# A change to a kernel

A Trainium2 kernel in raw Bass. Each change is traced through the code before it is run; then its result is given, and at the end why.

## The inputs

From the reference program:

~~~python
D_MODEL = 1024
BATCH = 1
SEQ = 256
DEPTH = 1
DEC_BATCH = 1
DEC_SEQ = 512
PAST_LEN = 128
GRID_W = 64
MIX_WIDTH = D_MODEL
NA_HEADS = 8
NA_HEAD_DIM = 64
NA_WIDTH = NA_HEADS * NA_HEAD_DIM
NA_ROWS = 8
NA_COLS = 16
RET_HEADS = 4
RET_HEAD_DIM = 128
RET_WIDTH = RET_HEADS * RET_HEAD_DIM
RET_CHUNK = 128
ROPE_BASE = 10000.0
IN_COLS = 3 * NA_WIDTH + 4 * RET_WIDTH
PEER_HEADS = 8
PEER_QDIM = 256
PEER_HALF = PEER_QDIM // 2
N_KEYS = 128
N_EXPERTS = N_KEYS * N_KEYS
PEER_TOPK = 16
PEER_BLOCK = 128
EPS = 1e-6
kernel_name = 'hymba_na_retnet_peer_encoder'
_drawn_inputs = setup_inputs
def setup_inputs(seed: int = 0) -> dict:
    key = jax.random.key(seed)
    ks = jax.random.split(key, 16)
    f32 = jnp.float32
    base = 1.0 - 2.0 ** (-5.0 - jnp.arange(RET_HEADS, dtype=f32))
    logit = jnp.log(base) - jnp.log1p(-base)
    return {
        'x_prompt': jax.random.normal(ks[0], (BATCH, SEQ, D_MODEL), f32),
        'x_sample': jax.random.normal(ks[1], (DEC_BATCH, DEC_SEQ, D_MODEL), f32),
        'norm1_g': 1.0 + 0.02 * jax.random.normal(ks[2], (DEPTH, D_MODEL), f32),
        'w_in': jax.random.normal(ks[3], (DEPTH, D_MODEL, IN_COLS), f32) * D_MODEL ** -0.5,
        'na_rpb': 0.1 * jax.random.normal(ks[4], (DEPTH, NA_HEADS, 2 * NA_ROWS - 1, 2 * NA_COLS - 1), f32),
        'ret_decay_fwd': logit[None, :] + 0.1 * jax.random.normal(ks[5], (DEPTH, RET_HEADS), f32),
        'ret_decay_bwd': logit[None, :] + 0.1 * jax.random.normal(ks[6], (DEPTH, RET_HEADS), f32),
        'ret_norm_g': 1.0 + 0.02 * jax.random.normal(ks[7], (DEPTH, RET_WIDTH), f32),
        'w_out': jax.random.normal(ks[8], (DEPTH, MIX_WIDTH, D_MODEL), f32) * MIX_WIDTH ** -0.5,
        'norm2_g': 1.0 + 0.02 * jax.random.normal(ks[9], (DEPTH, D_MODEL), f32),
        'peer_w_q': jax.random.normal(ks[10], (DEPTH, D_MODEL, PEER_HEADS * PEER_QDIM), f32) * D_MODEL ** -0.5,
        'peer_sub_keys': jax.random.normal(ks[11], (DEPTH, PEER_HEADS, 2, N_KEYS, PEER_HALF), f32) * PEER_HALF ** -0.5,
        'peer_u': jax.random.normal(ks[12], (DEPTH, N_EXPERTS, D_MODEL), f32) * D_MODEL ** -0.5,
        'peer_v': 0.5 * jax.random.normal(ks[13], (DEPTH, N_EXPERTS, D_MODEL), f32),
        'final_g': 1.0 + 0.02 * jax.random.normal(ks[14], (D_MODEL,), f32),
    }
def setup_inputs(seed=0):
    import zlib
    import numpy as np
    out = dict(_drawn_inputs(seed))
    spreads = {}
    factors = {}
    for name, (base, spread) in spreads.items():
        noise = np.random.default_rng([zlib.crc32(name.encode()), seed]).standard_normal(out[name].shape)
        drawn = base * np.exp(spread * noise) if base else spread * noise
        out[name] = __import__('jax').numpy.asarray(drawn.astype(out[name].dtype))
    for name, factor in factors.items():
        out[name] = (out[name] * factor).astype(out[name].dtype)
    return out
~~~

## The kernel

This version passes the check below. Parts that the changes do not touch are left out, as marked.

~~~python
import math
from contextlib import ExitStack
import concourse.bass as bass
import numpy as np
from concourse import mybir
F32 = mybir.dt.float32
F32R = mybir.dt.float32r
U32 = mybir.dt.uint32
ALU = mybir.AluOpType
ACT = mybir.ActivationFunctionType
AX = mybir.AxisListType
P = 128
D_MODEL = 1024
SEQ, DEC_SEQ = 256, 512
NT = (SEQ + DEC_SEQ) // P
TOK = NT * P
HALF = TOK // 2
TPH = NT // 2
# ... lines 19 to 23 left out
PEER_HEADS, TOPK, N_KEYS = 8, 16, 128
# ... lines 25 to 32 left out
HOT = 4
UNITS = NA_HEADS * NT
FIRST_TILE, TILES = (0, 2), (2, 4)
SPARSE = 3
DENSE = range(SPARSE, NT)
STEPS = 2 * N_KEYS
GATES_AT = {SPARSE: 184, SPARSE + 1: 209, SPARSE + 2: 234}
GATE_ROWS = 16
TURN_AT = {SPARSE: 161, SPARSE + 1: 171, SPARSE + 2: 179}
EXP_AT = {0: 25, 1: 46, 2: 140, 3: 152, 4: 164, 5: 174}
PARTS = 8
SLOTS = 5
CHUNK = 8
VISITS = SPARSE * P
NORM_AT = 64
# ... lines 48 to 53 stand in the diff
class Steps:
    def __init__(self, eng, sem):
        self.eng, self.sem, self.n = eng, sem, 0
    def add(self, ins):
        ins.then_inc(self.sem, 1)
        self.n += 1
    def settle(self):
        self.eng.wait_ge(self.sem, self.n)
def encoder_program(nc, a):
    KB = 1024
    base0 = -(-nc.sbuf_base // 32) * 32
    ctx = ExitStack()
    with ctx:
        def sb(name, at, shape, dt=F32):
            n = int(np.prod(shape[1:])) * 4
            assert base0 + at + n <= nc.sbuf_usable_end, (name, at, n)
            return nc.alloc_sbuf_tensor_at(name, shape, dt, offset=base0 + at)
# ... lines 71 to 74 left out
        at = 48 * KB
        small = {}
        for name, cols in (("ident", 128), ("iota", 128), ("g1", KD), ("g2", KD), ("dec_f", 4), ("dec_b", 4),
                           ("lg", 8), ("lgt", 40), ("ssq", 3 * NT), ("ms", 3 * NT), ("rms", 3 * NT),
                           ("rstd", 3 * NT), ("mx", UNITS), ("nmx", UNITS), ("psum_", UNITS), ("prec", UNITS),
                           ("winmask", GRID_W), ("ptok", 2)):
            small[name] = sb(name, at, [P, cols])
            at += -(-cols * 4 // 32) * 32
        s = small
        A0 = -(-at // 256) * 256
        assert A0 <= 52 * KB
        mix = sb("mix", A0, [P, 4, D_MODEL])
        x2 = sb("x2", A0, [P, 4, D_MODEL])
        raw = sb("raw", A0 + 16 * KB, [P, RING, 1024])
        sp_hi = sb("sp_hi", A0 + 32 * KB, [P, RING, 1024], F32R)
        sp_lo = sb("sp_lo", A0 + 48 * KB, [P, RING, 1024], F32R)
        R0 = A0 + 64 * KB
# ... lines 92 to 96 left out
        W0 = R0 + 32 * KB
        h_tile = sb("h_tile", W0, [P, 2, D_MODEL])
        junk = sb("junk", W0 + 8 * KB, [P, D_MODEL])
        band = sb("band", W0 + 12 * KB, [P, 2, BAND_ROWS, GRID_W])
        na_sc = sb("na_sc", W0 + 19 * KB, [P, 2, 512])
        na_p = sb("na_p", W0 + 23 * KB, [P, 2, 512])
        na_pt = sb("na_pt", W0 + 27 * KB, [P, 2, 512])
        att = sb("att", W0, [P, 2, 4, 512])
        rot_sin = sb("rot_sin", W0, [P, 2, 512])
        rot_cos = sb("rot_cos", W0 + 4 * KB, [P, 2, 512])
        dmat = sb("dmat", W0 + 16 * KB, [P, 2, DIFF])
        diff = sb("diff", W0 + 23 * KB, [P, DIFF])
        cos = sb("cos", W0 + 26 * KB + 512, [P, 512])
        sin = sb("sin", W0 + 28 * KB + 512, [P, 512])
        back0 = sb("back0", W0 + 8 * KB, [P, DIFF])
        back = sb("back", W0 + 26 * KB + 512, [P, DIFF])
        ngain = sb("ngain", W0 + 32 * KB + 512, [P, WIDTH])
        perm = sb("perm", W0 + 34 * KB + 512, [P, P])
        stats = sb("stats", W0 + 35 * KB, [P, 4 * RET_HEADS, 6])
        mv = sb("mv", W0 + 35 * KB + 576, [P, 4 * RET_HEADS, 2])
        ret_std = sb("ret_std", W0 + 35 * KB + 768, [P, 4 * RET_HEADS])
        ret_rs = sb("ret_rs", W0 + 35 * KB + 864, [P, 4 * RET_HEADS])
# ... lines 119 to 121 left out
        act_g = [sb("act_g0", R0, [P, 2, 2 * P]), sb("act_g1", A0 + 48 * KB, [P, 2, 4 * P])]
        sc = [sb(f"sc{t}", A0 + at * KB, [P, 16, N_KEYS]) for t, at in enumerate((0, 8, 0, 8, 16, 32))]
        rep = sb("rep", W0, [P, 4, N_KEYS])
        tv = sb("tv", W0 + 2 * KB, [P, 2, 16, TOPK])
        ti = sb("ti", W0 + 4 * KB, [P, 2, 16, TOPK], U32)
        tif = sb("tif", W0 + 6 * KB, [P, 2, 16, TOPK])
        keys_t = sb("keys_t", W0 + 12 * KB, [P, 16, N_KEYS])
        cand = sb("cand", W0 + 20 * KB, [P, PEER_HEADS, 256])
        T0 = W0 + 28 * KB
        bv = sb("bv", T0, [P, PEER_HEADS, TOPK])
        bp = sb("bp", T0 + 512, [P, PEER_HEADS, TOPK], U32)
        pa = sb("pa", T0 + 1024, [P, 2, P], U32)
        paf = sb("paf", T0 + 2048, [P, P])
        pbf = sb("pbf", T0 + 2560, [P, P])
        gexp = sb("gexp", T0 + 3072, [P, 2, PEER_HEADS, TOPK])
        gsum = sb("gsum", T0 + 4096, [P, PEER_HEADS])
# ... lines 138 to 147 stand in the diff
               sb("acc2", A0 + 24 * KB, [P, D_MODEL])]
        acc_odd = sb("acc_odd", V0 + 8 * KB, [P, D_MODEL])
        vidx = sb("vidx", V0 + 12 * KB, [P, SPARSE, P], U32)
        aidx = sb("aidx", V0 + 13 * KB + 512, [P, SPARSE, P], U32)
        sgate = sb("sgate", V0 + 15 * KB, [P, SPARSE, P])
        a_got = sb("a_got", V0 + 16 * KB + 512, [P, SPARSE, P])
        wts = sb("wts", V0 + 18 * KB, [P, SPARSE, P])
        picked = [sb(f"picked{i}", at, [P, D_MODEL])
                  for i, at in enumerate((0, 4 * KB, 8 * KB, 12 * KB, V0 + 19 * KB + 512))]
        v_raw = [sb(f"v_raw{k}", A0 + at * KB, [P, 1024]) for k, at in enumerate((32, 36, 44, 28))]
# ... lines 158 to 165 stand in the diff
        x2d = sb("x2d", 25 * KB, [P, SPARSE, D_MODEL])
        fgain = sb("fgain", 37 * KB, [P, D_MODEL])
        junk2 = sb("junk2", 41 * KB, [P, D_MODEL])
        acts = [nc.dram_tensor(f"acts{q}", (N_KEYS * P * TILES[q] * P, 1), F32, kind="Internal").ap()
# ... lines 170 to 172 left out
        ps = ctx.enter_context(nc.psum_tensor("ps", [P, 8, 512], F32))
        S = {n: sem(n) for n in (
# ... lines 175 to 182 left out
            "tk_chosen", "idx_turned", "idx_ready", "hot_ready", "hot_dist", "hot_a_ready",
            "gate_mm", "gate_evac", "gate_out3", "gate_out4", "fg_in",
# ... lines 185 to 193 left out
        v_in, gate_in, act_in_done = ([S[f"{n}{i}"] for i in range(RING)] for n in ("v_in", "g_in", "act_in"))
# ... lines 195 to 213 left out
        def tile_cols(t):
            return slice(t * P, (t + 1) * P)
# ... lines 216 to 233 left out
        def na_begins(q, n):
            return n // TILES[q] if 0 <= n < NA_HEADS * TILES[q] and n % TILES[q] == 0 else None
        def na_ends(q, n):
            per = TILES[q]
# ... lines 238 to 244 stand in the diff
        def u_split(step):
            return (S["u_lo"], by_pool[step]) if step in by_pool else (S["u_lo_dve"], by_dve[step])
        def u_slot(step):
            return step % RING if step < N_KEYS else 2 + step % 2
# ... lines 249 to 252 left out
        def gate_window(step):
            for t, first in GATES_AT.items():
                if first <= step < first + GATE_ROWS:
                    return t, (32 // GATE_ROWS) * (step - first)
            return None
        block = ctx.enter_context(nc.Block())
        @block.sync
        def _(sp):
# ... lines 261 to 271 left out
            def front_loads(q, first):
                cols = slice(FIRST_TILE[q] * P, (FIRST_TILE[q] + TILES[q]) * P)
                for c in range(first, C_END):
# ... lines 275 to 298 left out
            def store_part(step):
                n = N_KEYS // PARTS
                for t in DENSE[:-1]:
                    part = step - GATES_AT[t] - GATE_ROWS
                    if 0 <= part < PARTS:
                        sp.wait_ge(S["gate_evac"], 32 * (t - SPARSE + 1))
                        sp.dma_start(a["gates"][part * n:part * n + n, :, tile_cols(t)].rearrange("i j t -> j i t"),
# ... lines 306 to 308 left out
            def load_weights(r):
                sp.dma_start(act_in[r % RING][:, :], acts_rows[1][r, :, P:]).then_inc(act_in_done[r % RING], 16)
                sp.dma_start(g_in[r % RING][:, :], a["gates"][r, :, SPARSE * P:(NT - 1) * P]
# ... lines 312 to 336 left out
                load_u(step)
            for step in range(N_KEYS, STEPS):
                sp.wait_ge(*u_split(step))
                if step + 2 < STEPS:
                    load_u(step + 2)
# ... lines 342 to 349 stand in the diff
                sp.wait_ge(S[f"gate_out{t}"], 16 * PARTS)
            for k in range(2):
                sp.wait_ge(act_out[k], 8 * (STEPS - 28))
            for r in range(2):
                load_weights(r)
            sp.dma_start(acc[2][:, :], a["x2_park"][:, 2, :]).then_inc(acc_in[2], 16)
            store_act(STEPS - 1)
            for r in range(N_KEYS):
                if r == 0:
                    sp.wait_ge(S["a_done"], STEPS)
# ... lines 360 to 365 left out
                if r == 8:
                    for k in range(2):
                        sp.wait_ge(act_out[k], 8 * STEPS)
# ... lines 369 to 373 left out
            for t in range(NT):
                sp.wait_ge(S["y_out"], t + 1)
                sp.dma_start(a["y"][t], acc[t][:, :] if t < SPARSE else x2d[:, t - SPARSE, :]).then_inc(S["late_in"], 16)
            sp.wait_ge(S["late_in"], 16 * NT)
        @block.gpsimd
        def _(pool):
            steps = Steps(pool, S["pool_step"])
            steps.add(pool.memset(s["ident"][:, :], 0.0))
            pool.iota(s["iota"][:, :], [[1, P]], base=0, channel_multiplier=0,
                      allow_small_or_imprecise_dtypes=True).then_inc(S["pool_const"], 1)
            pool.iota(s["ptok"][:, :], [[P, 2]], base=0, channel_multiplier=1,
                      allow_small_or_imprecise_dtypes=True).then_inc(S["pool_const"], 1)
            steps.settle()
# ... lines 387 to 392 left out
            def u_part(step):
                pool.wait_ge(S["u_hi"], step + 1)
                k = u_slot(step)
                pool.tensor_tensor(sp_lo[:, k], raw[:, k], sp_hi[:, k].bitcast(F32), ALU.subtract
# ... lines 397 to 405 left out
            def fetch(n, first, end):
                k = n - first
                for m in ((CHUNK + 2 * k, CHUNK + 2 * k + 1) if k < CHUNK else (k + 2 * CHUNK,)):
                    if first + m < end:
                        pick_act(first + m)
# ... lines 411 to 427 left out
            for step in range(N_KEYS, STEPS):
# ... lines 429 to 433 left out
            for k in range(2):
                pool.wait_ge(act_out[k], 8 * STEPS)
# ... lines 436 to 440 left out
        def _(act):
# ... lines 442 to 449 left out
            def squares(q, n, m):
                nt = TILES[q]
                for i in range(m * (nt // 2), (m + 1) * (nt // 2)):
# ... lines 453 to 458 left out
                    col = NT * n + FIRST_TILE[q] + i
                    act.activation(junk[:, :], (mix, x2)[n][:, i, :], ACT.Square,
                                   accum_out=s["ssq"][:, col:col + 1]).then_inc(S["ss_done"], 1)
            def norm_cols(q, n, m):
                first = NT * n + FIRST_TILE[q] + m * (TILES[q] // 2)
                return slice(first, first + TILES[q] // 2)
# ... lines 465 to 468 left out
            def turned_hi(q, n, i, gain):
# ... lines 470 to 473 left out
                for k in range(KD):
                    src = ps[:, 2 + 2 * (tt % 2) + k // 4, tile_cols(k % 4)]
                    last = act.activation(ht_hi[q][:, k, tile_cols(i)], src, ACT.Copy, scale=gain[:, k:k + 1])
                last.then_inc(S["hi_evac"], 1)
            def heads_hi(q, i, k0, ready, done):
                act.wait_ge(*ready)
                last = act.activation(ht_hi[q][:, k0:k0 + 4, tile_cols(i)],
# ... lines 481 to 489 left out
            def front(q):
# ... lines 491 to 505 left out
                for n in range(units + 3):
                    if n < units:
# ... lines 508 to 512 left out
                        act.activation(na_p[:, n % 2, 0:L], na_sc[:, n % 2, 0:L], ACT.Exp, bias=s["nmx"][:, u:u + 1],
# ... lines 514 to 595 left out
            def hot_rows(t, g):
                n = 32 * (t - SPARSE) + g
                if n >= HOT:
                    act.wait_ge(S["gate_mm"], n - HOT + 1)
                act.wait_ge(S["idx_ready"], t - SPARSE + 1)
                for k in range(4):
                    tok = 4 * g + k
# ... lines 603 to 614 stand in the diff
                if r == 2:
                    act.wait_ge(act_out[1], 8 * STEPS)
                if r >= 3:
                    act.wait_ge(S["y_done"], r - 2)
                act.activation(v_hi[r % 3][:, :], v_raw[r % RING][:, :], ACT.Copy).then_inc(S["v_hi"], 1)
            def exponents(step):
                for t, at in EXP_AT.items():
                    if at == step:
# ... lines 623 to 657 left out
                        turned_hi(1, 0, i, s["g1"])
            front(1)
            for step in range(N_KEYS, N_KEYS + 2):
                u_hi(step)
# ... lines 662 to 671 stand in the diff
                    if first == 0 and t > SPARSE:
                        act.wait_ge(S[f"gate_out{t - 1}"], 16 * PARTS)
                    for g in range(first, first + 32 // GATE_ROWS):
                        act.wait_ge(S["gate_mm"], 32 * (t - SPARSE) + g + 1)
                        act.activation(stage[:, :, 4 * g:4 * g + 4],
                                       ps[:, 2 + g % HOT, :].rearrange("p (t i) -> p i t", t=4), ACT.Copy
                                       ).then_inc(S["gate_evac"], 1)
# ... lines 679 to 684 stand in the diff
            v_part(1)
            for r in range(N_KEYS):
                act.wait_ge(S["w_ready"], r + 1)
                if r >= 2:
# ... lines 689 to 692 left out
            for t in range(NT):
# ... lines 694 to 699 left out
                act.activation(junk2[:, :], acc[t][:, :] if t < SPARSE else x2d[:, t - SPARSE, :], ACT.Square,
                               accum_out=s["ssq"][:, 2 * NT + t:2 * NT + t + 1]).then_inc(S["end_ss"], 1)
                if t % 3 == 2:
                    m = t // 3
                    act.wait_ge(S["end_ms"], m + 1)
                    cols = slice(2 * NT + 3 * m, 2 * NT + 3 * m + 3)
                    act.activation(s["rms"][:, cols], s["ms"][:, cols], ACT.Sqrt).then_inc(S["end_rms"], 1)
        @block.tensor
        def _(pe):
            def exact(out, lhs, rhs, start, stop):
                for k, (l, r) in enumerate(((lhs[0], rhs[0]), (lhs[0], rhs[1]), (lhs[1], rhs[0]))):
                    last = pe.matmul(out, l, r, start=start and k == 0, stop=stop and k == 2,
                                     skip_group_check=True)
                return last
            def turn(q, n, i):
# ... lines 715 to 719 left out
                for k in range(KD):
                    last = pe.transpose(ps[:, bank + k // 4, tile_cols(k % 4)], h_tile[:, i % 2, tile_cols(k)],
                                        s["ident"][:, :])
                last.then_inc(S["tr_done"], 1)
            def t_part(q, c, first, end):
                n, w = t_index(c), TILES[q] * P
                sl = slot_of(q, c)
                if first == 0:
# ... lines 728 to 732 left out
                for e in range(first, end):
# ... lines 734 to 736 left out
                    last = pe.matmul(ps[:, n % 2, 0:w], lhs, x, start=e == 0, stop=e == 23, skip_group_check=True)
                if end == 24:
                    last.then_inc(S["t_done"], 1)
            def t_half(q, c, m):
# ... lines 741 to 746 left out
                for e in range(24):
# ... lines 748 to 750 left out
                    last = pe.matmul(ps[:, n % 2, cols], lhs, x, start=e == 0, stop=e == 23, skip_group_check=True)
# ... lines 752 to 769 left out
            def v_chunk(q, c):
                g, cc, sl = v_group(c), c % 4, slot_of(q, c)
                pe.wait_ge(*counted(q, "lo_ready", c + 1))
                for i in range(TILES[q]):
                    for kk in range(2):
                        k, cols = 2 * cc + kk, slice(kk * 512, kk * 512 + 512)
                        last = exact(ps[:, 2 + i, :], (ht_hi[q][:, k, tile_cols(i)], ht_lo[q][:, k, tile_cols(i)]),
# ... lines 777 to 781 left out
            def front(q):
# ... lines 783 to 794 left out
                for n in range(units + 3):
                    if n < units:
# ... lines 797 to 800 left out
                        pe.matmul(ps[:, 2 + n % 2, 0:w], na_qk[part, h // 2, tile_cols(i)],
                                  na_qk[part, 4 + h // 2, 0:w], start=True, stop=True
                                  ).then_inc(S["na_scored"], 1)
                    if 2 <= n <= units + 1:
# ... lines 805 to 808 left out
                        for k in range(nt):
                            last = pe.transpose(ps[:, 4 + u % 2, tile_cols(k)], na_p[:, u % 2, tile_cols(k)],
# ... lines 811 to 815 left out
                    if n >= 3:
# ... lines 817 to 821 left out
                        for k in range(nt):
                            last = pe.matmul(ps[:, 6 + u % 2, 0:NA_DIM], na_pt[:, u % 2, tile_cols(k)],
# ... lines 824 to 839 left out
                def ret_scores(h):
                    pe.wait_ge(*counted(q, "rot_done", 2 * h + 2))
                    for k in range(nt):
# ... lines 843 to 845 left out
                        pe.matmul(ps[:, 2 + n % 4, 0:w], ret_qk[:, 4 + h, tile_cols(k)],
                                  ret_qk[:, h, 0:w], start=True, stop=True).then_inc(S["ret_qk_done"], 1)
                ret_scores(0)
                for h in range(RET_HEADS):
                    if h + 1 < RET_HEADS:
                        ret_scores(h + 1)
                    if h < nt:
# ... lines 853 to 856 left out
                        for k in range(4):
                            last = pe.transpose(ps[:, h % 2, tile_cols(k)], mix[:, h, tile_cols(k)],
# ... lines 859 to 864 left out
                    for i in range(nt):
                        for k in range(nt):
                            last = pe.matmul(ps[:, 6 + h % 2, tile_cols(i)], att[:, h % 2, k, tile_cols(i)],
                                             ret_v[:, k, h * P:(h + 1) * P], start=k == 0, stop=k == nt - 1,
                                             skip_group_check=True)
# ... lines 870 to 875 left out
                for i in range(nt):
# ... lines 877 to 879 left out
                    for k in range(4):
                        last = pe.transpose(ps[:, i % 2, tile_cols(k)], mix[:, i, (4 + k) * P:(5 + k) * P],
# ... lines 882 to 899 left out
            def key_scores(q):
                pe.wait_ge(*counted(q, "t_evac", 32))
                pe.wait_ge(*counted(q, "keys_in", 16))
                for i in range(TILES[q]):
                    t = FIRST_TILE[q] + i
                    for g in range(4):
                        if t:
                            pe.wait_ge(S["evac"], 4 * t + g - 3)
                        for k in range(4):
                            last = pe.matmul(ps[:, 2 + g, tile_cols(k)], q_t[q][:, 4 * g + k, tile_cols(i)],
                                             keys_t[:, 4 * g + k, :], start=True, stop=True, skip_group_check=True)
# ... lines 911 to 918 left out
                    w = slice(k * P, (k + 1) * P)
                    last = exact(ps[:, step % 2, 0:TILES[q] * P], (sp_hi[:, sl, w], sp_lo[:, sl, w]),
                                 (ht_hi[q][:, k, :], ht_lo[q][:, k, :]), k == 0, k == KD - 1)
                if k1 == KD:
                    last.then_inc(S["a_done"], 1)
# ... lines 924 to 939 stand in the diff
                if t > SPARSE:
                    pe.wait_ge(S["idx_ready"], t - SPARSE)
                for k in range(3):
                    last = pe.transpose(ps[:, 6, tile_cols(k)], chosen[:, k, :], s["ident"][:, :])
                last.then_inc(S["idx_turned"], 1)
            def add_experts(r):
# ... lines 946 to 948 left out
                if r == 0:
                    pe.wait_ge(S["gate_evac"], 32 * SPARSE)
                    pe.wait_ge(S["idx_ready"], SPARSE)
                for d in range(SPARSE):
                    w = (w_hi[:, par, tile_cols(d)], w_lo[:, par, tile_cols(d)])
# ... lines 954 to 971 left out
            for step in range(N_KEYS, STEPS):
                for t in DENSE:
                    if TURN_AT[t] == step:
                        turn_choice(t)
                window = gate_window(step)
                if window:
                    t, first = window
                    for g in range(2):
                        gates(t, first + g)
# ... lines 981 to 986 left out
        def _(dve):
            steps = Steps(dve, S["dve_step"])
            def lo(q, c):
                k = slot_of(q, c)
                dve.wait_ge(*counted(q, "hi_ready", c + 1))
                dve.tensor_tensor(sp_lo[:, k], raw[:, k], sp_hi[:, k].bitcast(F32),
                                  ALU.subtract).then_inc(S["lo_ready"], 1)
            def norm_cols(q, n, m):
                first = NT * n + FIRST_TILE[q] + m * (TILES[q] // 2)
                return slice(first, first + TILES[q] // 2)
            def means(q, n, m):
                nt, cols = TILES[q], norm_cols(q, n, m)
                dve.wait_ge(*counted(q, "ss_done", nt * n + (m + 1) * (nt // 2)))
                dve.tensor_scalar(s["ms"][:, cols], s["ssq"][:, cols], 1.0 / D_MODEL, EPS, ALU.mult, ALU.add
                                  ).then_inc(S["ms_ready"], 1)
            def rstd(q, n, m):
# ... lines 1003 to 1005 left out
                steps.settle()
            def normed(q, n, i):
                src, col = ((mix, x2)[n], NT * n + FIRST_TILE[q] + i)
                if i >= 2:
                    dve.wait_ge(*counted(q, "tr_done", 2 * n * TILES[q] + i - 1))
                dve.tensor_scalar(h_tile[:, i % 2], src[:, i, :], s["rstd"][:, col:col + 1], None, ALU.mult
                                  ).then_inc(S["src_ready"], 1)
            def turned_lo(q, n, i, gain):
# ... lines 1014 to 1016 left out
                for k in range(KD):
                    src = ps[:, bank + k // 4, (k % 4) * P:(k % 4 + 1) * P]
                    hi_part = ht_hi[q][:, k, tile_cols(i)].bitcast(F32)
                    dst = ht_lo[q][:, k, tile_cols(i)]
                    last = dve.scalar_tensor_tensor(dst, src, gain[:, k:k + 1], hi_part, ALU.mult, ALU.subtract)
                last.then_inc(S["lo_evac"], 1)
            def heads_lo(q, i, k0, ready, done):
                dve.wait_ge(*ready)
                dve.tensor_tensor(ht_lo[q][:, k0:k0 + 4, tile_cols(i)],
                                  ps[:, i % 2, :].rearrange("p (k n) -> p k n", k=4),
                                  ht_hi[q][:, k0:k0 + 4, tile_cols(i)].bitcast(F32), ALU.subtract).then_inc(done, 1)
            def log_decays():
# ... lines 1029 to 1031 left out
                for k, src in enumerate((s["dec_f"], s["dec_b"])):
                    steps.add(dve.tensor_copy(d[:, 4 * k:4 * k + 4], src[:, :]))
                steps.settle()
                dve.tensor_scalar(y, d, -1.0, None, ALU.mult).then_inc(S["dve_step"], 1)
                steps.n += 1
                steps.settle()
                steps.add(dve.tensor_tensor(y, y, d, ALU.min))
                steps.settle()
# ... lines 1040 to 1042 left out
                steps.settle()
                steps.add(dve.reciprocal(z, z2))
                steps.settle()
                steps.add(dve.tensor_tensor(z, z, y, ALU.mult))
                steps.settle()
                steps.add(dve.tensor_tensor(z2, z, z, ALU.mult))
                steps.add(dve.memset(acc, 2.0 / 19))
                steps.settle()
                for odd in range(17, 0, -2):
                    steps.add(dve.tensor_tensor(acc, acc, z2, ALU.mult))
                    steps.settle()
                    steps.add(dve.tensor_scalar(acc, acc, 2.0 / odd, None, ALU.add))
                    steps.settle()
                steps.add(dve.tensor_tensor(acc, acc, z, ALU.mult))
                steps.add(dve.tensor_scalar(y, d, 0.0, None, ALU.min))
                steps.settle()
                steps.add(dve.tensor_tensor(lg[:, :], y, acc, ALU.subtract))
                steps.settle()
                steps.add(dve.tensor_scalar(lg[:, 4:8], lg[:, 4:8], -1.0, None, ALU.mult))
# ... lines 1062 to 1082 left out
            def front(q):
# ... lines 1084 to 1089 left out
                for n in range(units + 3):
# ... lines 1091 to 1108 left out
                    if n >= 3:
# ... lines 1110 to 1115 left out
                        dve.tensor_scalar(mix[:, i, h * NA_DIM:(h + 1) * NA_DIM], ps[:, 6 + (n - 3) % 2, 0:NA_DIM],
                                          s["prec"][:, u:u + 1], None, ALU.mult).then_inc(S["na_out"], 1)
# ... lines 1118 to 1124 left out
                def rotated(r):
# ... lines 1126 to 1130 left out
                    dve.tensor_tensor(rot_sin[:, r % 2, 0:L], ps[:, r % 2, 0:L], sin[:, 0:L],
                                      ALU.mult).then_inc(S["rot_s"], 1)
# ... lines 1133 to 1200 left out
                steps.settle()
                dve.wait_ge(*counted(q, "ret_copied", RET_HEADS))
                dve.wait_ge(*counted(q, "gate_ready", nt))
                for i in range(nt):
                    for h in range(RET_HEADS):
                        o = mix[:, i, WIDTH + h * P:WIDTH + (h + 1) * P]
                        k = i * RET_HEADS + h
                        last = dve.tensor_scalar(o, o, mv[:, k, 0:1], ret_rs[:, k:k + 1], ALU.subtract, ALU.mult)
                    steps.add(last)
                    steps.settle()
                    dve.tensor_tensor(mix[:, i, WIDTH:], mix[:, i, WIDTH:], ret_gate[:, i], ALU.mult
# ... lines 1212 to 1229 left out
            def best_keys(t):
                sl = t % 2
                for g in range(4):
# ... lines 1233 to 1238 left out
                    steps.settle()
# ... lines 1240 to 1243 left out
                    steps.settle()
# ... lines 1245 to 1247 left out
                    steps.settle()
# ... lines 1249 to 1251 left out
            def best_pairs(t):
# ... lines 1253 to 1255 left out
                steps.add(dve.tensor_tensor(cand[:, :, :].rearrange("p h (x y) -> p h x y", x=TOPK),
                                            v[:, :, 0, :, None].broadcast_to([P, PEER_HEADS, TOPK, TOPK]),
                                            v[:, :, 1, None, :].broadcast_to([P, PEER_HEADS, TOPK, TOPK]),
                                            ALU.add))
                steps.settle()
# ... lines 1261 to 1264 left out
                steps.settle()
# ... lines 1266 to 1270 left out
                steps.settle()
# ... lines 1272 to 1274 left out
                steps.settle()
# ... lines 1276 to 1279 left out
                dve.tensor_tensor(gexp[:, sl], bv[:, :, :], bv[:, :, 0:1].broadcast_to([P, PEER_HEADS, TOPK]),
                                  ALU.subtract).then_inc(S["tk_diff"], 1)
# ... lines 1282 to 1284 left out
                steps.settle()
# ... lines 1286 to 1288 left out
            def ranked(t):
                steps.settle()
                ones = ((one1[t > 1], paf), (one2[t > 1], pbf))
                for one, pos in ones:
                    last = dve.tensor_tensor(one[:, :, :], pos[:, :, None].broadcast_to([P, P, TOPK]),
                                             s["iota"][:, None, 0:TOPK].broadcast_to([P, P, TOPK]), ALU.is_equal)
                steps.add(last)
                steps.settle()
                keys = tif[:, t % 2].rearrange("p (h two) k -> p h two k", two=2)
                for k, (one, pos) in enumerate(ones):
                    o4 = one[:, :, :].rearrange("p (h k) j -> p h k j", h=PEER_HEADS)
                    last = dve.tensor_tensor(o4, o4, keys[:, :, k, None, :].broadcast_to([P, PEER_HEADS, TOPK, TOPK]),
                                             ALU.mult)
                steps.add(last)
            def choices(t):
# ... lines 1304 to 1308 left out
                steps.settle()
                steps.add(dve.reciprocal(grec[:, :], gsum[:, :]))
                steps.settle()
                share = chosen[:, 2, :] if t in DENSE else sgate[:, t, :]
                dve.tensor_tensor(share.rearrange("p (h k) -> p h k", h=PEER_HEADS), gexp[:, sl],
                                  grec[:, :, None].broadcast_to([P, PEER_HEADS, TOPK]), ALU.mult)
                for k, one in enumerate((one1[t > 1], one2[t > 1])):
                    last = dve.reduce_sum(chosen[:, k, :], one[:, :, :], AX.X)
                last.then_inc(S["tk_chosen"], 1)
                if t not in DENSE:
                    dve.wait_ge(S["tk_chosen"], t + 1)
                    dve.scalar_tensor_tensor(paf[:, :], chosen[:, 0, :], float(N_KEYS), chosen[:, 1, :],
                                             ALU.mult, ALU.add)
                    steps.add(dve.scalar_tensor_tensor(pbf[:, :], chosen[:, 0, :], 2.0 * N_KEYS, chosen[:, 1, :],
                                                       ALU.mult, ALU.add))
                    steps.settle()
                    dve.tensor_scalar(aidx[:, t, :], paf[:, :], float(P * TILES[t // 2]), s["ptok"][:, t % 2:t % 2 + 1], ALU.mult, ALU.add)
# ... lines 1326 to 1349 stand in the diff
                cols = slice(c * CHUNK % P, c * CHUNK % P + CHUNK)
                t = c * CHUNK // P
                dve.tensor_tensor(wts[:, t, cols], a_got[:, t, cols], sgate[:, t, cols], ALU.mult
                                  ).then_inc(S["w_chunk"], 1)
            def visit(n):
# ... lines 1355 to 1367 left out
                if k == 1:
                    if t:
                        dve.wait_ge(S["combined"], t)
                    last = dve.tensor_scalar(acc_odd[:, :], row, w, None, ALU.mult)
                else:
                    o = acc_odd if k % 2 else acc[t]
                    last = dve.scalar_tensor_tensor(o[:, :], row, w, o[:, :], ALU.mult, ALU.add)
# ... lines 1375 to 1385 left out
            def weights(r):
                dve.wait_ge(act_in_done[r % RING], 16 * (r // RING + 1))
                dve.wait_ge(gate_in[r % RING], 16 * (r // RING + 1))
                if r == 0:
                    dve.wait_ge(S["a_done"], STEPS)
# ... lines 1391 to 1393 left out
                dve.tensor_tensor(w_f[:, r % 2, 2 * P:], act_in[r % RING][:, 2 * P:], stage[:, r, :], ALU.mult)
                dve.tensor_tensor(w_f[:, r % 2, 0:2 * P], act_in[r % RING][:, 0:2 * P], g_in[r % RING][:, :], ALU.mult
                                  ).then_inc(S["w_ready"], 1)
            def weights_lo(r):
                dve.wait_ge(S["w_hi_ready"], r + 1)
                dve.tensor_tensor(w_lo[:, r % 2], w_f[:, r % 2], w_hi[:, r % 2].bitcast(F32), ALU.subtract
                                  ).then_inc(S["w_lo_ready"], 1)
            def v_part(r):
                dve.wait_ge(S["v_hi"], r + 1)
                if r == 2:
                    dve.wait_ge(S["a_done"], STEPS)
                dve.tensor_tensor(v_lo[r % 3][:, :], v_raw[r % RING][:, :], v_hi[r % 3][:, :].bitcast(F32), ALU.subtract
                                  ).then_inc(S["v_lo"], 1)
            def u_part(step):
# ... lines 1408 to 1411 left out
                dve.tensor_tensor(sp_lo[:, k], raw[:, k], sp_hi[:, k].bitcast(F32), ALU.subtract
                                  ).then_inc(S["u_lo_dve"], 1)
            split = N_KEYS
            def u_parts(last):
                nonlocal split
                for step in range(split, min(last + 1, STEPS)):
                    u_part(step)
                split = max(split, last + 1)
# ... lines 1420 to 1456 left out
            dve.wait_ge(S["sc_done"], 4 * NT)
# ... lines 1458 to 1466 left out
            best_pairs(5)
            ranked(5)
            turned_choice(4)
            choices(5)
# ... lines 1471 to 1479 stand in the diff
                share = rest * sum(weight[:step + 1 - first_free]) // sum(weight) - (done - FRONT_VISITS)
                if window:
                    t, first = window
                    u_parts(step + 1)
                    hot(t, first)
                    visits(min(share, 1))
                    hot(t, first + 1)
                    visits(max(share - 1, 0))
                else:
                    u_parts(step + 1)
                    visits(max(share, 0))
            visits(2 * P - done)
            v_part(0)
            weights(0)
# ... lines 1494 to 1503 left out
            def final(m):
                cols = slice(2 * NT + 3 * m, 2 * NT + 3 * m + 3)
                dve.wait_ge(S["end_ss"], 3 * m + 3)
                dve.tensor_scalar(s["ms"][:, cols], s["ssq"][:, cols], 1.0 / D_MODEL, EPS, ALU.mult, ALU.add
# ... lines 1508 to 1510 left out
                steps.settle()
                for t in range(3 * m, 3 * m + 3):
                    col = 2 * NT + t
                    o = acc[t][:, :] if m == 0 else x2d[:, t - SPARSE, :]
                    dve.scalar_tensor_tensor(o, o, s["rstd"][:, col:col + 1], fgain[:, :],
                                             ALU.mult, ALU.mult).then_inc(S["y_out"], 1)
# ... lines 1517 to 1542 left out
def laid_out(x_prompt, x_sample, norm1_g, w_in, na_rpb, ret_decay_fwd, ret_decay_bwd, ret_norm_g, w_out,
             norm2_g, peer_w_q, peer_sub_keys, peer_u, peer_v, final_g):
    x = np.concatenate([x_prompt[0], x_sample[0]]).reshape(NT, P, D_MODEL)
# ... lines 1546 to 1570 left out
def kernel(**inputs):
# ... lines 1572 to 1580 left out
    aps["scores"] = nc.dram_tensor("scores", (NT, P, 16, N_KEYS), F32, kind="Internal").ap()
    aps["x2_park"] = nc.dram_tensor("x2_park", (P, NT, D_MODEL), F32, kind="Internal").ap()
    aps["y"] = nc.dram_tensor("out_y", (NT, P, D_MODEL), F32, kind="ExternalOutput").ap()
# ... lines 1584 to 1587 left out
~~~

## The check

Each version is built for the chip and then run in the instruction-level simulator with its race detector on. The run must end, and the outputs must be finite and agree with the reference within bounds. A version can fail by a data race, a semaphore race, a deadlock, NaN or inf, wrong values, a read of memory that it has not written, or a refusal by the build. The simulator fills memory that was never written with NaN and refuses most reads of bytes that still belong to an earlier tile.

## Change 1, to the kernel above

~~~diff
--- before.py
+++ after.py
@@ -48,6 +48,7 @@
 ROT_LAG = 2
 ROT = [0, 4, 1, 5, 2, 6, 3, 7]
 FRONT_VISITS = 121
+TOP_K_END = N_KEYS + 53
 NEG = -1e30
 def seq_of(tile):
     return 0 if tile < SEQS[1][0] else 1
@@ -138,10 +139,8 @@
         grec = sb("grec", T0 + 4128, [P, PEER_HEADS])
         chosen = sb("chosen", T0 + 4160, [P, 3, P])
         idx_t = sb("idx_t", A0 + 16 * KB, [P, 4, SPARSE, P])
-        gate_hi = sb("gate_hi", A0 + 22 * KB, [P, SPARSE, P], F32R)
-        hot_a = sb("hot_a", A0, [P, HOT, 4, P], F32R)
-        hot_lo = sb("hot_lo", A0 + 32 * KB, [P, HOT, 4, P], F32R)
-        hot_b = sb("hot_b", A0 + 8 * KB, [P, HOT, 4, P], F32R)
+        hot_a = sb("hot_a", A0, [P, HOT, 4, P])
+        hot_b = sb("hot_b", A0 + 8 * KB, [P, HOT, 4, P])
         stage = sb("stage", R0, [P, N_KEYS, P])
         V0 = W0 + 36 * KB + 256
         acc = [sb("acc0", V0, [P, D_MODEL]), sb("acc1", V0 + 4 * KB, [P, D_MODEL]),
@@ -158,8 +157,7 @@
         v_hi = [sb(f"v_hi{k}", A0 + at * KB, [P, 1024], F32R) for k, at in enumerate((0, 4, 48))]
         v_lo = [sb(f"v_lo{k}", A0 + at * KB, [P, 1024], F32R) for k, at in enumerate((8, 12, 60))]
         act_in = [sb(f"act_in{k}", A0 + at * 512, [P, HALF]) for k, at in enumerate((104, 107, 112, 115))]
-        g_in = [sb(f"g_in{k}", at, [P, 2 * P])
-                for k, at in enumerate((W0 + 34 * KB, W0 + 35 * KB, A0 + 40 * KB, A0 + 41 * KB))]
+        g_in = [sb(f"g_in{k}", A0 + at * KB, [P, 2 * P]) for k, at in enumerate((22, 23, 40, 41))]
         w_f = sb("w_f", 16 * KB, [P, 2, HALF])
         w_hi = sb("w_hi", 19 * KB, [P, 2, HALF], F32R)
         w_lo = sb("w_lo", 22 * KB, [P, 2, HALF], F32R)
@@ -238,7 +236,7 @@
             return n // per if 0 <= n < NA_HEADS * per and n % per == per - 1 else None
         by_pool, by_dve = {}, {}
         for step in range(STEPS):
-            if step < 56 or N_KEYS <= step < N_KEYS + 56:
+            if step < 56 or N_KEYS <= step < TOP_K_END:
                 by_pool[step] = len(by_pool) + 1
             else:
                 by_dve[step] = len(by_dve) + 1
@@ -342,8 +340,8 @@
                 if step > N_KEYS:
                     store_act(step - 1)
                 store_part(step)
-                if step == STEPS - 5:
-                    sp.wait_ge(S["gate_mm"], 32 * SPARSE)
+                if step == STEPS - 24:
+                    sp.wait_ge(S["tk_chosen"], NT)
                     for r in range(2):
                         load_v(r)
             for t in DENSE[:-1]:
@@ -603,12 +601,12 @@
                     last = act.activation(hot_a[:, g % HOT, k, :], s["iota"][:, :], ACT.Abs, scale=-1.0,
                                           bias=idx_t[:, 0, t - SPARSE, tok:tok + 1])
                 last.then_inc(S["hot_dist"], 1)
-                act.wait_ge(S["hot_dist"], n + 1)
+                act.wait_ge(S["hot_dist"], n // 2 + 1)
                 for k in range(4):
                     tok = 4 * g + k
-                    last = act.activation(hot_a[:, g % HOT, k, :], hot_a[:, g % HOT, k, :].bitcast(F32), ACT.Relu,
-                                          scale=idx_t[:, 2, t - SPARSE, tok:tok + 1],
-                                          bias=gate_hi[:, t - SPARSE, tok:tok + 1].bitcast(F32))
+                    last = act.activation(hot_a[:, g % HOT, k, :], hot_a[:, g % HOT, k, :], ACT.Relu,
+                                          scale=idx_t[:, 3, t - SPARSE, tok:tok + 1],
+                                          bias=idx_t[:, 2, t - SPARSE, tok:tok + 1])
                 last.then_inc(S["hot_a_ready"], 1)
             def v_part(r):
                 act.wait_ge(v_in[r % RING], 16 * (r // RING + 1))
@@ -662,10 +660,6 @@
             scores_out(1)
             for step in range(N_KEYS, STEPS):
                 exponents(step)
-                window = gate_window(step + 1)
-                if window:
-                    for g in range(2):
-                        hot_rows(window[0], window[1] + g)
                 window = gate_window(step)
                 if window:
                     t, first = window
@@ -679,6 +673,9 @@
                 gelu(step)
                 if step + 2 < STEPS:
                     u_hi(step + 2)
+                window = gate_window(step + 1)
+                if window:
+                    hot_rows(window[0], window[1] + 1)
                 if step == STEPS - 2:
                     act.wait_ge(S["gate_mm"], 32 * SPARSE)
                     v_part(0)
@@ -924,16 +921,15 @@
             def gates(t, g):
                 n = 32 * (t - SPARSE) + g
                 pe.wait_ge(S["hot_ready"], n + 1)
-                pe.wait_ge(S["hot_a_ready"], n + 1)
+                if g % 2:
+                    pe.wait_ge(S["hot_a_ready"], n // 2 + 1)
                 if n >= HOT:
                     pe.wait_ge(S["gate_evac"], n - HOT + 1)
                 else:
                     pe.wait_ge(S["evac"], 4 * NT)
                 for k in range(4):
-                    pe.matmul(ps[:, 2 + g % HOT, tile_cols(k)], hot_b[:, g % HOT, k, :], hot_a[:, g % HOT, k, :],
-                              start=True, stop=False, skip_group_check=True)
-                    last = pe.matmul(ps[:, 2 + g % HOT, tile_cols(k)], hot_b[:, g % HOT, k, :], hot_lo[:, g % HOT, k, :],
-                                     start=False, stop=True, skip_group_check=True)
+                    last = pe.matmul(ps[:, 2 + g % HOT, tile_cols(k)], hot_b[:, g % HOT, k, :], hot_a[:, g % HOT, k, :],
+                                     start=True, stop=True, skip_group_check=True)
                 last.then_inc(S["gate_mm"], 1)
             def turn_choice(t):
                 pe.wait_ge(S["tk_chosen"], t + 1)
@@ -1326,24 +1322,23 @@
                     dve.tensor_scalar(vidx[:, t, :], pbf[:, :], float(P), None, ALU.add).then_inc(S["sparse_ready"], 1)
             def turned_choice(t):
                 dve.wait_ge(S["idx_turned"], t - SPARSE + 1)
-                dve.tensor_copy(idx_t[:, 0:2, t - SPARSE, :], ps[:, 6, 0:2 * P].rearrange("p (c n) -> p c n", c=2))
-                steps.add(dve.tensor_copy(gate_hi[:, t - SPARSE, :], ps[:, 6, 2 * P:3 * P]))
-                steps.settle()
-                dve.tensor_scalar(idx_t[:, 2, t - SPARSE, :], gate_hi[:, t - SPARSE, :].bitcast(F32), -1.0, None,
-                                  ALU.mult)
-                dve.tensor_tensor(idx_t[:, 3, t - SPARSE, :], ps[:, 6, 2 * P:3 * P],
-                                  gate_hi[:, t - SPARSE, :].bitcast(F32), ALU.subtract).then_inc(S["idx_ready"], 1)
+                dve.tensor_copy(idx_t[:, 0:3, t - SPARSE, :], ps[:, 6, 0:3 * P].rearrange("p (c n) -> p c n", c=3))
+                dve.tensor_scalar(idx_t[:, 3, t - SPARSE, :], ps[:, 6, 2 * P:3 * P], -1.0, None, ALU.mult
+                                  ).then_inc(S["idx_ready"], 1)
                 dve.wait_ge(S["idx_ready"], t - SPARSE + 1)
             def hot(t, g):
                 n = 32 * (t - SPARSE) + g
                 if n >= HOT:
                     dve.wait_ge(S["gate_mm"], n - HOT + 1)
-                dve.tensor_tensor(hot_b[:, g % HOT], s["iota"][:, None, :].broadcast_to([P, 4, P]),
-                                  idx_t[:, 1, t - SPARSE, 4 * g:4 * g + 4, None].broadcast_to([P, 4, P]), ALU.is_equal)
-                for q in range(4):
-                    tok = 4 * g + q
-                    last = dve.tensor_scalar(hot_lo[:, g % HOT, q, :], s["iota"][:, :], idx_t[:, 0, t - SPARSE, tok:tok + 1],
-                                             idx_t[:, 3, t - SPARSE, tok:tok + 1], ALU.is_equal, ALU.mult)
+                last = dve.tensor_tensor(hot_b[:, g % HOT], s["iota"][:, None, :].broadcast_to([P, 4, P]),
+                                         idx_t[:, 1, t - SPARSE, 4 * g:4 * g + 4, None].broadcast_to([P, 4, P]),
+                                         ALU.is_equal)
+                if g % 2 == 0:
+                    for q in range(4):
+                        tok = 4 * g + q
+                        last = dve.tensor_scalar(hot_a[:, g % HOT, q, :], s["iota"][:, :],
+                                                 idx_t[:, 0, t - SPARSE, tok:tok + 1],
+                                                 idx_t[:, 2, t - SPARSE, tok:tok + 1], ALU.is_equal, ALU.mult)
                 last.then_inc(S["hot_ready"], 1)
             def weigh(c):
                 dve.wait_ge(a_in[c % 4], 16 * CHUNK * (c // 4 + 1))
@@ -1471,9 +1466,11 @@
             turned_choice(5)
             hot(SPARSE, 0)
             hot(SPARSE, 1)
-            u_parts(N_KEYS + 56)
-            first_free = N_KEYS + 56
-            weight = [11 if gate_window(step + 1) else 8 for step in range(first_free, STEPS)]
+            u_parts(TOP_K_END)
+            first_free = TOP_K_END
+            def stores(step):
+                return any(0 <= step - GATES_AT[t] - GATE_ROWS < PARTS for t in DENSE[:-1])
+            weight = [23 if gate_window(step + 1) else 4 if stores(step) else 17 for step in range(first_free, STEPS)]
             rest = 2 * P - done
             for step in range(first_free, STEPS):
                 window = gate_window(step + 1)
~~~

### Trace

1. Hunks in order.
 - `TOP_K_END = N_KEYS + 53` is 181; it replaces 184 (`N_KEYS + 56`).
 - `gate_hi` and `hot_lo` go; `hot_a` (A0 to A0+8K) and `hot_b` (A0+8K to A0+16K) become F32.
 - `g_in[0]` and `g_in[1]` move to A0+22K and A0+23K.
 - `by_pool` covers second-half steps 128 to 180.
 - The first `load_v` pair moves to step 232 and waits `tk_chosen >= NT`.
 - `hot_rows`: `hot_dist` counts by `n // 2`; scale and bias come from `idx_t` rows 3 and 2.
 - ACT builds only odd groups, after `u_hi(step + 2)`.
 - PE `gates`: one fp32 matmul per token, with `hot_a_ready` awaited on odd groups only.
 - `turned_choice`: three rows copied, row 3 negated.
 - `hot`: `hot_b` always, `hot_a` for even g.
 - DVE tail: `first_free` becomes 181, with new weights.

2. Space. `hot_a` is 4·4·128·4 = 8192 bytes, ending where `hot_b` starts. `idx_t` is 4·3·128·4 = 6144 bytes, A0+16K to A0+22K. Each `g_in` is 1024 bytes, so the first two fill 22K to 24K, and `acc2` starts at 24K. No overlap appears. In the second half `u_slot` gives slots 2 and 3, so `raw` uses only 24K to 32K. `sc[4]` (16K to 24K) was consumed well before the loads, which follow `sp.wait_ge(S[f"gate_out{t}"], 16 * PARTS)`. Closed.

3. Does the earlier `load_v` overwrite live bytes? `v_raw[0]` and `v_raw[1]` sit at A0+32K and 36K, over `sc[5]` (32K to 40K). The old tenant `hot_lo` no longer exists. `tk_chosen` reaches 6 in `choices(5)`, which follows `best_keys(5)` and its `steps.settle()` calls. The body of `load_v` is left out, but the printed wait covers `sc[5]`. DVE reaches `choices(5)` without needing SP step 232, so no cycle arises.

4. Does handing steps 181 to 183 to DVE make a cycle with the turn at 179? PE needs splits up to 178 before `turn_choice(5)`; `by_pool` supplies up to 180. DVE passes `turned_choice(5)` before `u_parts(181)`. The filter in `u_part` is left out; the printed order does not close a cycle.

5. Arithmetic and legality. The ACT row is Relu(g − g·|d|): g where the distance is 0 and 0 at integer distance 1 or more, for a positive g. The DVE even row is `is_equal` times g. Both operands of the matmul are now F32, with `start=True, stop=True`, so no second pass is needed. The Trainium skill gives PE an fp32 accumulation into PSUM, and the kernel already runs fp32 matmuls with `na_qk`. Closed.

6. ACT counts. Odd n = 1, 3, 5 gives `hot_dist` waits 1, 2, 3, one increment per call. PE odd n waits `n // 2 + 1` on `hot_a_ready`: 1, 2, 3. ACT at step 183 sees `gate_window(184)` = (3, 0) and calls `hot_rows(3, 1)`; at step 184 it calls `hot_rows(3, 3)`; at 249 none, since `gate_window(250)` is None. The last call of the last tile is at step 248, g = 31. That is 16 per tile. Closed.

7. DVE counts of `hot`. Explicit calls first: `hot(SPARSE, 0)` and `hot(SPARSE, 1)`, taking `hot_ready` to 2. The loop is now `for step in range(first_free, STEPS)` from 181, with `window = gate_window(step + 1)`. Steps 181 and 182 give `gate_window(182)` and `gate_window(183)`, both None. Step 183 gives `gate_window(184)`: 184 <= 184 < 200, first = 2·0 = 0, so the result is (3, 0).
 The body then calls `hot(3, 0)` and `hot(3, 1)` a second time. With the former start at 184 the first window was (3, 2), so the explicit pair stood in for step 183. Is a line present that skips the pair? The diff prints the loop head and the window line; then come `share = ...`, `if window:` and the calls. None skips it.

8. Effect of the repeat. For n = 0 and 1, `if n >= HOT` is false, so the second calls have no `gate_mm` wait. They rewrite `hot_b[:, 0]`, `hot_a[:, 0]` and `hot_b[:, 1]`, and take `hot_ready` to 4.
 PE `gates(3, 0)` at step 184 waits `hot_ready >= 1`, met by the first call, and `evac`. Could another wait order it after the rewrite? The DVE split of step 184 is issued by `u_parts(184)` before the repeated calls, so its `u_lo_dve` count does not cover them. Step 185's split follows them, but PE reaches the step-184 gates before needing it. `hot_a_ready` comes from ACT, which waits `idx_ready` and not the repeat. So PE's read of slot 0 and DVE's second write have no order. The bytes would be the same values, but the accesses still conflict.

9. The offset persists. Increments run h0, h1, h0, h1, h2, h3, so h2 makes 5. PE n = 2 waits `hot_ready >= 3`, met by the repeated h0, while `hot_b[:, 2]` and `hot_a[:, 2]` are written only at DVE step 184. For n = 3 the wait is 4, met by the repeated h1; ACT's count protects its `hot_a`, not `hot_b[:, 3]`.
 Middle trip, n = 4: the wait is 5, met by h2, but slot 0 must be written by h4, the sixth distinct call position plus one (count 7). In the last trip, n = 95, the wait is 96, met by h93, two groups early. Each group therefore reads `hot_b` with no order after its own write. Stale rows could give wrong gates if PE wins.

10. Could it hang instead? Every `hot_ready` wait is weaker than intended, and DVE's `gate_mm` waits in the repeat are skipped for n < 4. Later `hot` waits `n - HOT + 1`, for instance h4 needs `gate_mm >= 1`, which PE supplies. No cycle comes from the surplus. All `hot_ready` increments come from DVE's one queue, so two engines do not compete for a count.

11. Remaining places. `weight` has 75 entries from 181 and its slice index starts at 1; `visits(2 * P - done)` finishes any remainder. `turned_choice` reads bank 6, and the next `turn_choice` waits `idx_ready`. Both close.

12. Weighing: the duplicated `hot(3, 0)` and `hot(3, 1)` are certain from the printed loop bounds, independent of schedule. The first consequence is an unordered DVE write against PE reads of `hot_a`/`hot_b` around step 184, then the missing order for every later group. Stale gate values would be a later symptom. The forecast is a data race in SBUF reported by the detector.

Verdict before the run: it fails with a data race (chance of passing: 4 in 100).

### Result

The version failed with a data race.

~~~text
RaceCondition: Single-core race (core 0)
WRITE(hot_b_133) without proper synchronization with prior op READ(hot_b_133) which is PE instruction #7554, but this WRITE is only synchronized with PE instructions through #7529.
Prior Instruction I-17357 :  PE Matmult wait:S[evac]>=24 out=[dt.float32@ps_set+1024:[[4096, 128], [1, 128]]] in=[dt.float32@hot_a_132_set:[[2048, 128], [1, 128]], dt.float32@hot_b_133_set:[[2048, 128], [1, 128]]] start_tensor_calc=True stop_tensor_calc=True tile_size=(128, 128) tile_position=(0, 0) 
Current Instruction I-25492 : DVE TensorTensor out=[dt.float32@hot_b_133_set:[[2048, 128], [1, 512]]] in=[dt.float32@iota_54_set:[[128, 128], [0, 4], [1, 128]], dt.float32@idx_t_131_set+384:[[1536, 128], [1, 4], [0, 128]]] op=AluOpType.is_equal 
~~~

## Trying a fix

Steps 7 to 9 found it: I-25492, writing `hot_b` from `idx_t` offset 384, is the repeated `hot(3, 0)`; I-17357, PE #7554 with `evac` at 24, is group 0's read. Each group needs one build and one count, so the explicit pair goes; step 183 supplies both.

~~~diff
--- before.py
+++ after.py
@@ -1465,6 +1465,4 @@
             choices(5)
             turned_choice(5)
-            hot(SPARSE, 0)
-            hot(SPARSE, 1)
             u_parts(TOP_K_END)
             first_free = TOP_K_END
~~~

Each `hot` group now runs once, so `hot_ready` is n + 1 when group n is built, and its fifth build waits for PE's read of the slot. The new risk is order: the first pair now follows the visits of steps 181 and 182, which need Pool. PE already needs the split of step 184, issued after those visits, so a new cycle is unlikely. A fault hidden by the race, perhaps around the earlier `load_v`, remains possible. Chance of passing: 86 in 100.

The patched version passed the check.

The printed lines now give one build and one `hot_ready` count per group, and the pass bears that out; the chip was not tried. The patch cures the fault: the rewrite and the surplus counts are both gone, and no wait is added. It gives up building groups 0 and 1 before the `visits` of steps 181 and 182. Group 1 now also follows `visits(min(share, 1))` of step 183, which the reasoning before the run did not name and which the split of step 184 does not follow. The earlier `load_v` and the new weights passed with the rest, not alone. That the order with Pool closes no cycle was only likely before the run, since lines that decide it are left out; the run did end.

## Why change 1 failed

The rule, from the code: the wait for n + 1 on `hot_ready` names group n only while each group raises the count once, and a slot's rewrite must be ordered after the reads of what the slot held. The former start at 184 protected both, since the loop began at group 2.

On a chip the repeat writes the same values, but the surplus lets groups from 2 on read `hot_b` stale or unwritten. The Trainium skill says engines synchronise only through semaphores; not run.

The trace in hindsight. The forecast was right, by the right cause. Step 7 decided it, and step 8 named the reported pair.

In step 9, "the sixth distinct call position plus one" is loosely put: h4 is the fifth distinct group and the seventh call, so its count 7 is right. Step 9 is false at "Each group therefore reads `hot_b` with no order after its own write": groups 0 and 1 wait 1 and 2, met by their own first calls; the gap starts at group 2. Step 10 is false at "Every `hot_ready` wait is weaker than intended" for the same reason: the waits of groups 0 and 1 keep their strength.

The pass of the patched version settles, for the simulator, the doubts of steps 3 and 4. Step 4 rested on the left-out filter in `u_part`, and step 3 on the left-out body of `load_v`.

To carry over. When a loop's start moves earlier and the first trips were issued by hand before it, run the new first trips: check that no slot is rewritten without being ordered after its reads, and that the semaphore counts still name the same groups.
